# A change to a kernel

A Trainium2 kernel in raw Bass. Each change is traced through the code before it is run; then its result is given, and at the end why.

## The inputs

From the reference program:

~~~python
D_MODEL = 1024
BATCH = 1
SEQ = 512
DEPTH = 2
DEC_BATCH = 1
DEC_SEQ = 32
PAST_LEN = 1024
CHUNK = 64
POOL_WINDOWS = (2, 4, 8, 16)
POOL_GROUPS = len(POOL_WINDOWS)
POOL_WIDTH = D_MODEL // 2
POOL_GD = POOL_WIDTH // POOL_GROUPS
POOL_BUF = max(POOL_WINDOWS) - 1
RET_HEADS = 4
RET_DK = D_MODEL // 8
RET_DV = D_MODEL // 8
RET_WIDTH = RET_HEADS * RET_DV
N_BRANCH = 2
IN_WIDTH = POOL_WIDTH + 4 * RET_WIDTH + N_BRANCH * D_MODEL
D_FF = ((8 * D_MODEL // 3 + 127) // 128) * 128
N_MOD = 9
ROPE_BASE = 10000.0
EPS = 1e-6
kernel_name = "hybrid_pool_retention_streaming_step"
F32 = jnp.float32
_drawn_inputs = setup_inputs
def setup_inputs(seed: int = 0) -> dict:
    key = jax.random.key(seed)
    ks = jax.random.split(key, 24)
    D = D_MODEL
    def nrm(k, shape, s):
        return jax.random.normal(k, shape, jnp.float32) * s
    return {
        "x_prompt": nrm(ks[0], (BATCH, SEQ, D), 1.0),
        "x_sample": nrm(ks[1], (DEC_BATCH, DEC_SEQ, D), 1.0),
        "c_prompt": nrm(ks[2], (BATCH, D), 1.0),
        "c_sample": nrm(ks[3], (DEC_BATCH, D), 1.0),
        "cache_pool": nrm(ks[4], (DEPTH, DEC_BATCH, POOL_BUF, POOL_WIDTH), 1.0),
        "state_ret": nrm(ks[5], (DEPTH, DEC_BATCH, RET_HEADS, RET_DK, RET_DV), 0.3),
        "w_ada": nrm(ks[6], (DEPTH, D, N_MOD * D), 0.5 * D ** -0.5),
        "b_ada": nrm(ks[7], (DEPTH, N_MOD * D), 0.01),
        "norm_g": 1.0 + nrm(ks[8], (DEPTH, 3, D), 0.1),
        "w_up1": nrm(ks[9], (DEPTH, D, 2 * D_FF), D ** -0.5),
        "w_down1": nrm(ks[10], (DEPTH, D_FF, D), D_FF ** -0.5),
        "w_up2": nrm(ks[11], (DEPTH, D, 2 * D_FF), D ** -0.5),
        "w_down2": nrm(ks[12], (DEPTH, D_FF, D), D_FF ** -0.5),
        "w_in": nrm(ks[13], (DEPTH, D, IN_WIDTH), D ** -0.5),
        "pool_map": nrm(ks[14], (DEPTH, POOL_GROUPS, POOL_GD, POOL_GD), POOL_GD ** -0.5),
        "pool_scale": 1.0 + nrm(ks[15], (DEPTH, POOL_WIDTH), 0.1),
        "w_pool_out": nrm(ks[16], (DEPTH, POOL_WIDTH, D), POOL_WIDTH ** -0.5),
        "ret_gn": 1.0 + nrm(ks[17], (DEPTH, RET_WIDTH), 0.1),
        "w_ret_out": nrm(ks[18], (DEPTH, RET_WIDTH, D), RET_WIDTH ** -0.5),
        "w_o": nrm(ks[19], (DEPTH, D, D), D ** -0.5),
        "final_g": 1.0 + nrm(ks[20], (D,), 0.1),
    }
def setup_inputs(seed=0):
    import zlib
    import numpy as np
    out = dict(_drawn_inputs(seed))
    spreads = {}
    factors = {'ret_gn': 3.525}
    for name, (base, spread) in spreads.items():
        noise = np.random.default_rng([zlib.crc32(name.encode()), seed]).standard_normal(out[name].shape)
        drawn = base * np.exp(spread * noise) if base else spread * noise
        out[name] = __import__('jax').numpy.asarray(drawn.astype(out[name].dtype))
    for name, factor in factors.items():
        out[name] = (out[name] * factor).astype(out[name].dtype)
    return out
~~~

## The kernel

This version passes the check below. Parts that the changes do not touch are left out, as marked.

~~~python
from contextlib import ExitStack
import numpy as np
import concourse.bass as bass
from concourse import mybir
ALU = mybir.AluOpType
ACT = mybir.ActivationFunctionType
F32 = mybir.dt.float32
F32R = mybir.dt.float32r
P = 128
D = 1024
TP, TS = 512, 32
T = TP + TS
HT = T // 2
# ... lines 14 to 16 left out
HK = FF // P // 2
HEADS, DK = 4, 128
# ... lines 19 to 22 left out
SLOT = 2 * KD * P
# ... lines 24 to 29 left out
JB = TP // P
# ... lines 31 to 36 left out
K_ID, K_ONE, K_EPS, K_COS, K_SIN = 0, 128, 256, 258, 258 + T
K_MASK = K_SIN + T
K_XI = K_MASK + HEADS * TP
K_ZETA = K_XI + HEADS * TS
K_ZETAS = K_ZETA + HEADS * JB
K_GBLK = K_ZETAS + HEADS
K_INV = K_GBLK + HEADS
K_ALL = K_INV + GROUPS * 16
# ... lines 45 to 56 stand in the diff
        SLOTS[step_] = len(SLOTS) % 2
def moved(layer, stage):
    first, last = ((4, 16), (16, 24), (24, 36), (36, 36))[2 * layer + stage // 2]
# ... lines 60 to 65 left out
    def at(self, more=0):
        return self.n + more
    def step(self, k=1):
        self.n += k
def halves(ap):
    return ap.rearrange("p (h t) -> p h t", h=2)
def trunk_kernel(nc, x_prompt, x_sample, c_prompt, c_sample, cache_pool, state_ret, w_ada, b_ada,
# ... lines 73 to 76 left out
    with ctx:
        def sb(name, shape, dt=F32, stack=ctx):
            return stack.enter_context(nc.sbuf_tensor(name, [P, *shape], dt))
        def sem(name):
            return ctx.enter_context(nc.semaphore(name))
# ... lines 82 to 86 left out
        const = sb("const", [K_ALL])
# ... lines 88 to 94 left out
        s_old = sb("s_old", [HEADS, DK])
        s_new = [sb(f"s_new{p}", [2, DK]) for p in range(2)]
        tmp = sb("tmp", [2, T])
        rstd = sb("rstd", [T])
# ... lines 99 to 107 left out
        with ExitStack() as st:
            u_hi, u_lo = sb("u_hi", [HK, T], F32R, st), sb("u_lo", [HK, T], F32R, st)
            ada_raw = [sb(f"ada_raw{n}", [2, 512], stack=st) for n in range(RING)]
            ada_acc = [sb(f"ada_acc{n}", [2, 512], stack=st) for n in range(2)]
        with ExitStack() as st:
            q = sb("q", [HEADS, T], stack=st)
            with ExitStack() as st2:
                k = sb("k", [HEADS, T], stack=st2)
# ... lines 116 to 122 stand in the diff
                    first = sb("first", [16], stack=st3)
                    gn_sq = sb("gn_sq", [T], stack=st3)
                    masked_s = sb("masked_s", [TS], stack=st3)
                    q_xi = sb("q_xi", [TS], stack=st3)
                    pool_rows = sb("pool_rows", [2, 512], stack=st3)
                m_hi, m_lo = sb("m_hi", [KD // 2, T], F32R, st2), sb("m_lo", [KD // 2, T], F32R, st2)
            ry_hi, ry_lo = sb("ry_hi", [HEADS, T], F32R, st), sb("ry_lo", [HEADS, T], F32R, st)
        acc = ctx.enter_context(nc.psum_tensor("acc", [P, 4, 512], F32))
        ps_mod = ctx.enter_context(nc.psum_tensor("ps_mod", [P, 512], F32))
        ps_misc = ctx.enter_context(nc.psum_tensor("ps_misc", [P, 512], F32))
        ps_sum = ctx.enter_context(nc.psum_tensor("ps_sum", [P, 2, 512], F32))
        ident = const[:, K_ID:K_ID + P]
        cos, sin = const[:, K_COS:K_COS + T], const[:, K_SIN:K_SIN + T]
        eps = const[:, K_EPS:K_EPS + 1]
# ... lines 137 to 152 left out
        acc_ready = [sem(f"acc_ready{p}") for p in range(2)]
        acc_free = [sem(f"acc_free{p}") for p in range(2)]
# ... lines 155 to 169 left out
        halo_ready = sem("halo_ready")
        tails_t = sem("tails_t")
        tails_ok = sem("tails_ok")
        tails_out = sem("tails_out")
        doubled = sem("doubled")
        yp_ready = sem("yp_ready")
        sc_ready = sem("sc_ready")
        masked_ok = sem("masked_ok")
        y_ready = sem("y_ready")
        y_copied = sem("y_copied")
# ... lines 180 to 185 stand in the diff
        gated = sem("gated")
        out_copied = sem("out_copied")
        out_done = [sem(f"out_done{p}") for p in range(2)]
        dve_step = sem("dve_step")
        def pair_banks(p, columns=HT):
            return acc[:, 2 * p:2 * p + 2, 0:columns]
# ... lines 192 to 217 left out
        def tallies(count):
            return [Tally() for _ in range(count)]
        @block.sync
        def _(sp):
# ... lines 222 to 255 left out
            def layer_loads(layer):
# ... lines 257 to 267 left out
                for kind, n in MID:
                    slot = SLOTS.get((kind, n))
# ... lines 270 to 298 left out
            for t in range(TOK):
# ... lines 300 to 302 left out
                else:
                    sp.dma_start(y_sample[0], y_out[0:TS, t % 2, :]).then_inc(out_done[t % 2], 16)
# ... lines 305 to 307 left out
        def _(pool):
            rounded, squared, added = tallies(3)
            def odd_h(q):
                kk, half = q % KD, q // KD
                own = slice(half * HT, (half + 1) * HT)
# ... lines 313 to 316 left out
            def add_squares(first):
                squared.step(2)
                for n in range(1, KD - 1):
                    pool.wait_ge(x_squared, squared.at(n - 1))
                    if n >= 2:
                        pool.wait_ge(sq_added, added.at())
# ... lines 323 to 331 left out
            def window_sums(g, layer):
                pool.wait_ge(tails_ok, layer * 2 + (g // 2 + 1))
# ... lines 334 to 336 left out
                for n in range(g + 1):
# ... lines 338 to 340 left out
                    pool.tensor_tensor(dst[:, 2 * span - 1:PW], src[:, 2 * span - 1:PW], src[:, span - 1:PW - span],
                                       ALU.add).then_inc(doubled, 1)
# ... lines 343 to 345 left out
            def bring(layer, stage):
                for l, c in moved(layer, stage):
                    for kp in range(4):
                        slot = ada.n % RING
                        pool.wait_ge(ada_used, ada.at(1 - RING))
                        pool.dma_start(ada_raw[slot][:, :, :], ada_source(l, c, kp)).then_inc(ada_landed[slot], 16)
# ... lines 352 to 358 left out
                turn()
                bring(layer, 2)
                turn(last=layer == DEPTH - 1)
# ... lines 362 to 368 stand in the diff
                pe.wait_ge(w_split, unit.at(1))
                unit.step()
            def take(p):
                pe.wait_ge(acc_free[p], pairs[p].at(1))
            def done(p, ins):
                ins.then_inc(acc_ready[p], 1)
                pairs[p].step()
# ... lines 376 to 389 left out
            def unit_half(p, hf, bank, follow=False, second=False):
# ... lines 391 to 403 left out
                else:
                    for b in range(2):
                        if second and b:
                            begin_unit()
                        last = product(acc[:, 2 * bank + b, 0:HT], lambda a, kk: w[a][:, b, kk, :],
# ... lines 409 to 415 stand in the diff
                    take(hf)
                    for b in range(2):
                        last = product(acc[:, 2 * hf + b, 0:HT], lambda a, kk: w[a][:, b, kk, :],
                                       parts(h_hi, h_lo, hf), KD)
# ... lines 420 to 425 stand in the diff
                    return
                ada.step(4)
# ... lines 428 to 454 left out
            def column_sum(part, *hfs):
                src = (sq_sum, square_of(KD - 1))[part]
                if part == 0:
                    added.step(KD - 2)
                    pe.wait_ge(sq_added, added.at())
# ... lines 460 to 474 left out
            for kk in range(KD):
                p = kk % 2
                take(p)
                for b in range(JB):
                    pe.matmul(acc[:, 2 * p, b * P:(b + 1) * P], x_in[:, b, kk * P:(kk + 1) * P], ident,
                              is_transpose=True, start=True, stop=True)
                done(p, pe.matmul(acc[:, 2 * p + 1, 0:TS], x_in[0:TS, JB, kk * P:(kk + 1) * P], ident[0:TS, 0:TS],
                                  is_transpose=True, start=True, stop=True))
# ... lines 483 to 492 left out
            def ffn(todo):
                for half in range(2):
                    place = half * (2 * HK + KD) - 4
                    for n in range(HK):
                        if half == 0 and n == 0:
                            begin_unit()
                            unit_half(0, 0, 0, follow=True)
                            pe.wait_ge(second_begun, seconds.at(1))
# ... lines 501 to 509 left out
                    for n in range(KD):
# ... lines 511 to 513 left out
                        for hf in range(2):
                            last = product(acc[:, 2 * (n % 2) + hf, 0:HT], lambda a, kk: w[a][:, kk, :],
                                           parts(u_hi, u_lo, hf), HK,
                                           u_first + hf if n == 0 else None)
                            if half and n == KD - 1 and hf == 0:
                                done(1, last)
                                column_sum(0, 0, 1)
# ... lines 521 to 580 stand in the diff
                                     start=True, stop=True)
                last.then_inc(group_summed, 1)
            def middle():
                for kind, n in MID:
                    slot = SLOTS.get((kind, n))
                    if (kind, n) == MID[0]:
                        begin_unit()
                        seconds.step()
# ... lines 589 to 597 stand in the diff
                                                 pf[:, b, c0:c0 + HALO], ident, is_transpose=True, start=True,
                                                 stop=True)
                        last.then_inc(tails_t, 1)
                    elif kind == "v":
                        begin_unit()
                        w = w_view(slot, "p (k n) -> p k n", SLOT, k=KD)
                        for t in range(TOK):
                            p = (n * TOK + t) % 2
                            rows = P if t < JB else TS
                            take(p)
# ... lines 608 to 613 stand in the diff
                        for e in range(2):
                            g = 2 * n + e
                            yp_t.step()
                            pe.wait_ge(yp_ready, yp_t.at())
                            take(e)
                            for hf in range(2):
# ... lines 620 to 627 stand in the diff
                for mh in range(2):
                    def gate_out(i):
                        block_unit(0)
# ... lines 631 to 683 left out
            for t in range(TOK):
# ... lines 685 to 692 left out
                for kk in range(KD):
                    last = pe.matmul(acc[0:rows, 2 * p + kk // 4, (kk % 4) * P:(kk % 4 + 1) * P],
                                     x[:, kk, t * P:t * P + rows], ident, is_transpose=True, start=True, stop=True)
# ... lines 696 to 702 stand in the diff
            for p in range(2):
                act.sem_inc(s_out[p], 32)
            for p in range(2):
                act.sem_inc(acc_free[p], 1)
            act.dma_start(const[:, 0:K_COS], consts[:, 0:K_COS]).then_inc(ident_in, 16)
            act.dma_start(x_in[:, 0:JB, :], x_prompt[0].rearrange("(b p) f -> p b f", p=P)).then_inc(x_landed, 16)
            act.dma_start(x_in[0:TS, JB, :], x_sample[0]).then_inc(x_landed, 16)
            load_vectors(act, 1, rows_landed)
            layer_of = [0]
            groups, = tallies(1)
            def copy_row(c):
                act.wait_ge(ada_used, 4 * (c + 1))
                act.activation(mod_row[0:2, c, :], first_bank(c)[0:2, :], ACT.Copy).then_inc(row_copied, 1)
            def rest_of_const():
                act.dma_start(const[:, K_COS:K_ALL], consts[:, K_COS:K_ALL]).then_inc(const_in, 16)
            def split(p, n=SLOT):
                act.wait_ge(raw_landed[p], lands[p].at(1) * 32)
                act.activation(w_hi[p][:, 0:n], raw[p][:, 0:n], ACT.Copy).then_inc(w_rounded, 1)
                lands[p].step()
            def wait_group(p):
                act.wait_ge(acc_ready[p], pairs[p].at(1))
                pairs[p].step()
            def square(n, x_new, a=0, b=T):
                act.wait_ge(*x_new)
                if n >= 2:
                    act.wait_ge(sq_added, added.at(max(n - 2, 1)))
                act.activation(square_of(n)[:, a:b], x[:, n, a:b], ACT.Square).then_inc(x_squared, 1)
                if n == KD - 1 and b == T:
                    added.step(KD - 2)
            def norm_root(hf):
                norms.step()
                act.wait_ge(sums_ready, norms.at())
                act.activation(rstd[:, hf * HT:(hf + 1) * HT], ps_sum[:, hf, 0:HT], ACT.Sqrt, scale=1.0 / D, bias=eps)\
                    .then_inc(root_ok, 1)
            def round_h(s, q):
# ... lines 738 to 740 left out
                act.wait_ge(scaled, scale_t.at())
                for a, b, g in own_spans(half):
                    last = act.activation(h_hi[:, kk, a:b], to[:, a - half * HT:b - half * HT], ACT.Identity,
                                          bias=coef[:, s, 0, kk, g:g + 1], scale=1.0)
# ... lines 745 to 773 left out
            act.activation(c_silu[:, :], ps_mod[:, 0:2 * KD], ACT.Silu).then_inc(c_ok, 1)
# ... lines 775 to 779 left out
            for layer in range(DEPTH):
# ... lines 781 to 783 left out
                act.activation(cache_t[:, layer * R_CACHE:(layer + 1) * R_CACHE],
                               ps_sum[:, 1, o + R_ALL:o + R_ALL + R_CACHE], ACT.Copy).then_inc(rows_copied, 1)
# ... lines 786 to 791 left out
            def ffn(s, last_stage):
                def swish(p):
                    wait_group(p)
                    act.activation(acted[:, p, 0, :], acc[:, 2 * p, 0:HT], ACT.Silu).then_inc(acted_ok, 1)
                for half in range(2):
# ... lines 797 to 813 left out
                    split(half, W_DOWN)
                    for n in range(KD - half):
                        down_steps(n, n % 2, half == 1)
                        if half and n == 0:
                            act.activation(rstd[:, 0:1], eps, ACT.Sqrt)
# ... lines 819 to 841 stand in the diff
                    if kind == "qk":
                        for hf in range(2):
                            wait_group(hf)
                            z = tmp[:, hf, :].rearrange("p (a t) -> p a t", a=2)
# ... lines 846 to 869 stand in the diff
                                                  ps_misc[0:HALO, s * 256:(s + 1) * 256], ACT.Copy)
                        last.then_inc(tails_ok, 1)
                        if n == 1:
                            act.wait_ge(tails_ok, pf_t.at())
                            for s, out in enumerate((pool_prompt, pool_sample)):
                                act.dma_start(out.rearrange("l a t f -> t l (a f)")[:, layer_of[0], :],
                                              pool_rows[0:HALO, s, :]).then_inc(tails_out, 16)
                    elif kind == "map":
                        for e in range(2):
                            wait_group(e)
# ... lines 880 to 896 stand in the diff
                            if n:
# ... lines 898 to 903 stand in the diff
                    def gate_out(i):
                        for hf in range(2):
                            wait_group(hf)
                            act.activation(acted[:, hf, :, :], pair_banks(hf), ACT.Tanh, scale=0.5)\
                                .then_inc(acc_free[hf], 1)
# ... lines 909 to 928 left out
            for layer in range(DEPTH):
# ... lines 930 to 944 left out
                act.wait_ge(tails_out, layer * 32 + 64)
# ... lines 946 to 949 left out
            for t in range(TOK):
# ... lines 951 to 954 left out
                act.activation(y_out[0:rows, p, :].rearrange("p (b n) -> p b n", b=2), acc[0:rows, 2 * p:2 * p + 2, :],
                               ACT.Copy).then_inc(out_copied, 1)
            act.wait_ge(tails_out, 32 * DEPTH + 32)
            for p in range(2):
                act.wait_ge(s_out[p], 64 * DEPTH + 32)
# ... lines 960 to 966 stand in the diff
                ins.then_inc(dve_step, 1)
                steps.step()
            def settled():
                dve.wait_ge(dve_step, steps.at())
# ... lines 971 to 974 left out
            def two_parts(hi, lo, src, done):
                step(dve.tensor_copy(hi, src))
                settled()
                dve.tensor_tensor(lo, src, f(hi), ALU.subtract).then_inc(done, 1)
            def freed(p):
                dve.wait_ge(acc_free[p], pairs[p].at(1))
            def split(p, n=SLOT):
# ... lines 982 to 984 left out
            def ada_rows(todo, place):
# ... lines 986 to 988 left out
                slot, to = ada.n % RING, ada_acc[n % 2]
                dve.wait_ge(ada_landed[slot], 16 * (ada.n // RING + 1 - (DIRECT - slot + RING - 1) // RING))
                if kp == 0 and chunk.n >= 2:
                    dve.wait_ge(mods_summed, chunk.at(-1))
                if kp:
                    dve.wait_ge(ada_used, ada.n)
                for e in range(2):
                    for g in range(2):
# ... lines 997 to 1000 left out
                        if e:
                            dve.wait_ge(dve_step, steps.at(-1))
# ... lines 1003 to 1041 left out
            def reciprocal_root(hf):
                norms.step()
                dve.wait_ge(root_ok, norms.at())
                step(dve.reciprocal(rstd[:, cols(hf)], rstd[:, cols(hf)]))
                settled()
            def make_h(s, half, after=None):
                def scale(q):
# ... lines 1049 to 1080 left out
            def half_x(hf, s):
                dve.wait_ge(acc_ready[1], pair1.at(1))
# ... lines 1083 to 1088 left out
                last.then_inc(acc_free[1], 1)
# ... lines 1090 to 1115 left out
            def update_x(n, p, s):
                dve.wait_ge(acc_ready[p], pairs[p].at(1))
# ... lines 1118 to 1122 left out
                last.then_inc(acc_free[p], 1)
            dve.wait_ge(ident_in, 16)
            dve.tensor_copy(ones[:, :], const[:, K_ONE:K_ONE + P]).then_inc(ones_ok, 1)
# ... lines 1126 to 1128 left out
            for kk in range(KD):
                p = kk % 2
                dve.wait_ge(acc_ready[p], pairs[p].at(1))
                pairs[p].step()
                dve.tensor_copy(x[:, kk, 0:TP], acc[:, 2 * p, :])
                dve.tensor_copy(x[:, kk, TP:T], acc[:, 2 * p + 1, 0:TS]).then_inc(acc_free[p], 1)
            ada.step(DIRECT)
            def ffn(s, todo, last_stage):
                def evict(n, hf, p):
                    u_t.step()
                    dve.wait_ge(acted_ok, u_t.at())
                    dve.tensor_tensor(prod[:, p, 0, :], acted[:, p, 0, :], acc[:, 2 * p + 1, 0:HT],
                                      ALU.mult).then_inc(acc_free[p], 1)
# ... lines 1142 to 1147 left out
                for half in range(2):
                    place = half * (2 * HK + KD) - 4
# ... lines 1150 to 1178 left out
            def window_means(g, b):
                w = WINDOWS[g]
                sums_t.step(g + 1)
                dve.wait_ge(doubled, sums_t.at())
                src, other = win[g % 2], win[(g + 1) % 2]
                step(dve.tensor_tensor(first[:, :], src[:, HALO:HALO + 16],
                                       const[:, K_INV + 16 * g:K_INV + 16 * g + 16], ALU.mult))
                for a, n, c in ((HALO, TP, 0), (S0, TS, TP)):
                    step(dve.scalar_tensor_tensor(other[:, c:c + n], src[:, a:a + n], 1.0 / w, pf[:, b, a:a + n],
                                                  ALU.mult, ALU.subtract))
                settled()
# ... lines 1190 to 1215 stand in the diff
                        split(n)
                    if kind == "qk":
                        for hf in range(2):
# ... lines 1219 to 1221 left out
                            for a, (dst, scale) in enumerate(((q, 1.0), (k, DK ** -0.5))):
                                step(dve.scalar_tensor_tensor(dst[:, n, cols(hf)], acc[:, 2 * hf + a, 0:HT], scale,
                                                              cos[:, cols(hf)], ALU.mult, ALU.mult))
                                step(dve.scalar_tensor_tensor(z[:, a], z[:, a], scale, sin[:, cols(hf)],
                                                              ALU.mult, ALU.mult))
                            settled()
                            for a, dst in enumerate((q, k)):
# ... lines 1229 to 1237 stand in the diff
                            dve.wait_ge(tails_t, tails.at())
                        step(dve.memset(pf[:, :, 0:HALO], 0.0))
                        cache = cache_t[:, :].rearrange("p (l t g) -> p l g t", l=DEPTH, g=GROUPS)
                        for b in range(2):
                            last = dve.tensor_copy(pf[:, b, HALO + TP:S0], cache[:, layer, 2 * n + b, :])
# ... lines 1243 to 1248 stand in the diff
                        for e in range(2):
                            g = 2 * n + e
# ... lines 1251 to 1266 stand in the diff
                        settled()
                        step(dve.tensor_tensor(q[:, n, :], q[:, n, :], rstd[:, :], ALU.mult))
# ... lines 1269 to 1274 stand in the diff
                            freed(hf)
                            for b in range(2):
                                hd = 2 * n + b
                                last = dve.scalar_tensor_tensor(q[:, hd, cols(hf)], q[:, hd, cols(hf)],
                                                                vec_t[:, bass.ds(layer * R_ALL + (R_GN + hd), 1)],
# ... lines 1280 to 1282 left out
                    elif kind == "ret":
                        dve.wait_ge(gated, gated_t.at())
                        for hd in (2 * n, 2 * n + 1):
                            two_parts(ry_hi[:, hd, :], ry_lo[:, hd, :], q[:, hd, :], side_ready)
                for mh in range(2):
                    def gate_out(i):
# ... lines 1289 to 1291 left out
                        for hf in range(2):
                            dve.wait_ge(acc_ready[hf], pairs[hf].at(1))
                            pairs[hf].step()
                            dve.scalar_tensor_tensor(prod[:, hf, :, :], acted[:, hf, :, :], 1.0, pair_banks(hf),
                                                     ALU.add, ALU.mult).then_inc(acc_free[hf], 1)
# ... lines 1297 to 1313 left out
            for layer in range(DEPTH):
                turn(0, None if layer == 0 else 2)
                ffn(0, moved(layer, 0), False)
                turn(1, 0)
                make_h(1, 1, lambda q: split_second() if q == KD + 4 else None)
                if layer == 0:
                    dve.wait_ge(const_in, 16)
                middle(layer)
                turn(2, 1)
                ffn(2, moved(layer, 2), layer == DEPTH - 1)
                tails.step()
            half_x(0, 2)
            reciprocal_root(0)
            half_x(1, 2)
            for half in range(2):
                if half:
                    reciprocal_root(1)
                for kk in range(KD):
                    dve.scalar_tensor_tensor(x[:, kk, cols(half)], x[:, kk, cols(half)], vec_t[:, R_FG + kk:R_FG + kk + 1],
                                             rstd[:, cols(half)], ALU.mult, ALU.mult).then_inc(h_ready[0], 1)
# ... lines 1334 to 1339 left out
def constants():
# ... lines 1341 to 1347 left out
    out[:, K_COS:K_COS + T] = np.tile(np.cos(ang), (2, 1))
# ... lines 1349 to 1378 left out
~~~

## The check

Each version is built for the chip and then run in the instruction-level simulator with its race detector on. The run must end, and the outputs must be finite and agree with the reference within bounds. A version can fail by a data race, a semaphore race, a deadlock, NaN or inf, wrong values, a read of memory that it has not written, or a refusal by the build. The simulator fills memory that was never written with NaN and refuses most reads of bytes that still belong to an earlier tile.

## Change 1, to the kernel above

~~~diff
--- before.py
+++ after.py
@@ -45,12 +45,15 @@
 RING = 3
 DIRECT = 16
 FIRST_RING = 5
-MID = (("pool", 0), ("w", 0), ("qk", 0), ("w", 1), ("win", 0), ("win", 1), ("v", 0), ("w", 0), ("qk", 1),
-       ("head", 0), ("w", 1), ("split", 0), ("pool", 1), ("mean", 0), ("w", 0), ("qk", 2), ("var", 0), ("head", 1),
-       ("w", 1), ("norm", 0), ("split", 1), ("win", 2), ("v", 1), ("mean", 1), ("w", 0), ("qk", 3), ("var", 1),
-       ("head", 2), ("w", 1), ("norm", 1), ("split", 2), ("win", 3), ("g", 0), ("mean", 2), ("map", 0),
-       ("var", 2), ("w", 0), ("head", 3), ("w", 1), ("gate", 0), ("norm", 2), ("split", 3), ("g", 1), ("ret", 0),
-       ("mean", 3), ("w", 0), ("map", 1), ("var", 3), ("w", 1), ("norm", 3), ("gate", 1), ("ret", 1))
+MID = (("pool", 0), ("w", 0), ("qk", 0), ("tail", 0), ("w", 1), ("win", 0), ("qk", 1), ("sc", 0), ("w", 0), ("win", 1),
+       ("v", 0), ("val", 0), ("sc", 1), ("w", 1), ("qk", 2), ("state", 0), ("val", 1), ("w", 0), ("pool", 1), ("sc", 2),
+       ("w", 1), ("state", 1), ("norm", 0), ("qk", 3), ("w", 0), ("tail", 1), ("v", 1), ("val", 2), ("sc", 3), ("w", 1),
+       ("g", 0), ("norm", 1), ("win", 2), ("w", 0), ("state", 2), ("val", 3), ("gate", 0), ("map", 0), ("w", 1),
+       ("win", 3), ("g", 1), ("norm", 2), ("mean", 3), ("w", 0), ("map", 1), ("w", 1), ("state", 3), ("var", 3),
+       ("norm", 3), ("gate", 1), ("ret", 0), ("ret", 1))
+INNER = {("qk", 2): ("mean", 0), ("pool", 1): ("var", 0), ("qk", 3): ("mean", 1), ("v", 1): ("var", 1),
+         ("g", 0): ("mean", 2), ("g", 1): ("var", 2)}
+MASKED = (0, TP, 2 * TP - P, 3 * TP - 3 * P, 4 * TP - 6 * P)
 SLOTS = {}
 for step_ in MID:
     if step_[0] in ("qk", "v", "pool", "map", "g"):
@@ -116,7 +119,7 @@
                 v = sb("v", [TOK, HEADS * DK], stack=st2)
                 yp_hi, yp_lo = sb("yp_hi", [GROUPS, T], F32R, st2), sb("yp_lo", [GROUPS, T], F32R, st2)
                 with ExitStack() as st3:
-                    masked = sb("masked", [2, TP], stack=st3)
+                    masked = sb("masked", [MASKED[JB]], stack=st3)
                     kz = sb("kz", [TOK, DK], stack=st3)
                     pf = sb("pf", [2, PW], stack=st3)
                     win = [sb(f"win{n}", [PW], stack=st3) for n in range(2)]
@@ -180,6 +183,10 @@
         s_landed = sem("s_landed")
         s_out = [sem(f"s_out{p}") for p in range(2)]
         gn_squared = sem("gn_squared")
+        kt_ready = sem("kt_ready")
+        kz_ok = sem("kz_ok")
+        state_ready = sem("state_ready")
+        state_ok = sem("state_ok")
         group_summed = sem("group_summed")
         group_read = sem("group_read")
         side_ready = sem("side_ready")
@@ -362,7 +369,7 @@
         @block.tensor
         def _(pe):
             unit, ada, pair0, pair1, squares, h0, h1, u_t, tails, yp_t, mask_t, y_t, gn_t, side_t, layers, \
-                seconds, added = tallies(17)
+                seconds, added, heads, kz_t = tallies(19)
             pairs, hs = (pair0, pair1), (h0, h1)
             mm = pe.matmul
             def begin_unit():
@@ -409,7 +416,7 @@
                                        parts(h_hi, h_lo, hf), KD)
                 done(bank, last)
             layers_begun = [0]
-            def block_unit(p, place=None):
+            def block_unit(p, place=None, between=None):
                 begin_unit()
                 w = w_view(p, "p (b k n) -> p b k n", SLOT, b=2, k=KD)
                 for hf in range(2):
@@ -420,6 +427,8 @@
                     done(hf, last)
                     if place is not None:
                         mods(place[0], place[1] + hf)
+                    if hf == 0 and between is not None:
+                        group_sum(*between)
             def mods(todo, place):
                 n, behind = divmod(place - LATE - 3, 4)
                 if behind or not 0 <= n < len(todo):
@@ -521,60 +530,59 @@
                                 column_sum(1, 0)
                         done(n % 2, last)
                         mods(todo, place + n)
-            def head(hd):
+            def scores(hd):
+                def score(b, out):
+                    return pe.matmul(out, k[:, hd, b * P:(b + 1) * P], q[:, hd, b * P:TP], start=True, stop=True)
+                pe.wait_ge(tails_ok, tails.at())
+                score(1, ps_misc[:, 0:TP - P])
+                score(3, ps_misc[:, TP - P:TP]).then_inc(sc_ready, 1)
+                pe.wait_ge(state_ok, heads.at())
+                score(0, ps_mod[:, :]).then_inc(sc_ready, 1)
+                pe.wait_ge(y_copied, y_t.at(1))
+                pe.wait_ge(group_read, gn_t.at())
+                for b in range(JB):
+                    last = pe.matmul(ps_sum[:, 0, b * P:(b + 1) * P], k[:, hd, b * P:(b + 1) * P], ident,
+                                     is_transpose=True, start=True, stop=True)
+                last.then_inc(kt_ready, 1)
+                pe.matmul(ps_sum[0:TS, 1, 320:320 + P], k[:, hd, TP:T], ident, is_transpose=True, start=True, stop=True)
+                score(2, ps_sum[:, 1, 0:2 * P])
+                pe.matmul(ps_sum[0:TS, 1, 256:256 + TS], k[:, hd, TP:T], q[:, hd, TP:T], start=True, stop=True)\
+                    .then_inc(sc_ready, 1)
+                mask_t.step(JB + 2)
+                kz_t.step()
+            def values(hd):
                 own = slice(hd * DK, (hd + 1) * DK)
-                take(0)
-                pe.wait_ge(acc_free[1], pair1.at(0))
-                for b in range(JB):
-                    pe.matmul(acc[:, 0, b * P:(b + 1) * P], k[:, hd, b * P:(b + 1) * P], ident,
-                              is_transpose=True, start=True, stop=True)
-                done(0, pe.matmul(acc[0:TS, 1, 0:P], k[:, hd, TP:T], ident, is_transpose=True, start=True, stop=True))
-                bank = (ps_mod, ps_misc)
-                def scores(b):
-                    pe.matmul(bank[b % 2][:, 0:TP - b * P], k[:, hd, b * P:(b + 1) * P], q[:, hd, b * P:TP],
-                              start=True, stop=True).then_inc(sc_ready, 1)
-                def values(b):
-                    mask_t.step()
-                    pe.wait_ge(masked_ok, mask_t.at())
-                    pe.matmul(ps_sum[:, 0, b * P:TP], v[:, b, own], masked[:, b % 2, 0:TP - b * P],
-                              start=(b == 0), stop=(b == JB - 1))
                 if hd == 0:
                     layers.step()
                     pe.wait_ge(s_landed, layers.at() * 16)
-                scores(0)
-                if hd < 2:
-                    tails.step()
-                    pe.wait_ge(tails_ok, tails.at())
-                scores(1)
-                pe.wait_ge(y_copied, y_t.at(1))
+                for p in range(2):
+                    pe.wait_ge(acc_free[p], v_copied[p])
+                pe.wait_ge(kz_ok, kz_t.at())
+                pe.wait_ge(masked_ok, mask_t.at())
                 pe.wait_ge(group_read, gn_t.at())
-                values(0)
-                scores(2)
-                values(1)
-                scores(3)
-                values(2)
-                pe.matmul(ps_sum[0:TS, 1, 0:TS], k[:, hd, TP:T], q[:, hd, TP:T], start=True, stop=True)\
-                    .then_inc(sc_ready, 1)
-                values(3)
-                mask_t.step(2)
-                pe.wait_ge(masked_ok, mask_t.at())
-                pe.matmul(ps_sum[:, 1, 64:64 + TS], v[0:TS, JB, own], masked_s[0:TS, :], start=True, stop=False)
-                pe.matmul(ps_sum[:, 1, 64:64 + TS], s_old[:, hd, :], q_xi[:, :], start=False, stop=True)\
+                for b in range(JB):
+                    pe.matmul(ps_sum[:, 0, b * P:TP], v[:, b, own], masked[:, MASKED[b]:MASKED[b + 1]],
+                              start=(b == 0), stop=(b == JB - 1))
+                pe.matmul(ps_sum[:, 1, 288:288 + TS], v[0:TS, JB, own], masked_s[0:TS, :], start=True, stop=False)
+                pe.matmul(ps_sum[:, 1, 288:288 + TS], s_old[:, hd, :], q_xi[:, :], start=False, stop=True)\
                     .then_inc(y_ready, 1)
                 y_t.step()
-                pe.wait_ge(acc_free[0], pair0.at(1))
-                take(1)
                 for b in range(JB):
-                    pe.matmul(acc[:, 2, 0:DK], kz[:, b, :], v[:, b, own], start=(b == 0), stop=(b == JB - 1))
-                done(1, pe.matmul(acc[:, 3, 0:DK], kz[0:TS, JB, :], v[0:TS, JB, own], start=True, stop=True))
+                    pe.matmul(ps_mod[:, 0:DK], kz[:, b, :], v[:, b, own], start=(b == 0), stop=(b == JB - 1))
+                pe.matmul(ps_mod[:, DK:2 * DK], kz[0:TS, JB, :], v[0:TS, JB, own], start=True, stop=True)\
+                    .then_inc(state_ready, 1)
+                heads.step()
+            v_copied = [0, 0]
             def group_sum(kind, hd):
                 gn_t.step()
                 if kind == "mean":
-                    pe.wait_ge(y_copied, y_t.at(1))
                     src = q[:, hd, :]
                 else:
                     pe.wait_ge(gn_squared, gn_t.at() // 2)
                     src = gn_sq[:, :]
+                pe.wait_ge(y_copied, y_t.at(1))
+                pe.wait_ge(kz_ok, kz_t.at())
+                pe.wait_ge(masked_ok, mask_t.at())
                 pe.wait_ge(group_read, gn_t.at(-1))
                 for hf in range(2):
                     last = pe.matmul(ps_sum[:, hf, 0:HT], const[:, K_ONE:K_ONE + P], src[:, cols(hf)],
@@ -589,9 +597,13 @@
                         unit_half(slot, 0, 0, follow=True)
                         unit_half(slot, 1, 1, follow=True)
                     elif kind in ("qk", "g", "pool"):
-                        block_unit(slot)
+                        block_unit(slot, between=INNER.get((kind, n)))
                     if kind == "pool":
-                        pe.wait_ge(acc_free[1], pair1.at(1))
+                        pf_full = pair1.at(1)
+                    elif kind == "tail":
+                        tails.step()
+                        pe.wait_ge(acc_free[1], pf_full)
+                        pe.wait_ge(masked_ok, mask_t.at())
                         for s, c0 in enumerate((HALO + TP - HALO, PW - HALO)):
                             for b in range(2):
                                 last = pe.matmul(ps_misc[0:HALO, (2 * s + b) * P:(2 * s + b + 1) * P],
@@ -608,6 +620,9 @@
                             done(p, product(acc[0:rows, 2 * p, 0:256],
                                             lambda a, kk: (h_hi, h_lo)[a][:, kk, t * P:t * P + rows],
                                             lambda b, kk: w[b][:, kk, :], KD))
+                            if t == 2 and (kind, n) in INNER:
+                                group_sum(*INNER[kind, n])
+                        v_copied[:] = pair0.at(1), pair1.at(1)
                     elif kind == "map":
                         begin_unit()
                         w = w_view(slot, "p (g n) -> p g n", 2 * P, g=2)
@@ -620,8 +635,10 @@
                                 last = product(acc[:, 2 * e + hf, 0:HT], lambda a, kk: w[a][:, e, :],
                                                lambda b, kk: (yp_hi, yp_lo)[b][:, g, cols(hf)], 1)
                             done(e, last)
-                    elif kind == "head":
-                        head(n)
+                    elif kind == "sc":
+                        scores(n)
+                    elif kind == "val":
+                        values(n)
                     elif kind in ("mean", "var"):
                         group_sum(kind, n)
                 side_t.step(4 + 4)
@@ -696,7 +713,7 @@
                 done(p, last)
         @block.scalar
         def _(act):
-            land0, land1, pair0, pair1, norms, added, scale_t, pf_t, y_t, gated_t, gn_t = tallies(11)
+            land0, land1, pair0, pair1, norms, added, scale_t, pf_t, y_t, gated_t, sc_t, kz_t, heads = tallies(13)
             pairs, lands = (pair0, pair1), (land0, land1)
             act.sem_inc(y_copied, 1)
             act.sem_inc(tails_out, 32)
@@ -819,23 +836,40 @@
                         if not (half == 1 and last_stage and n >= KD - 2):
                             split((half + 1 + n) % 2, W_DOWN if n + 2 < KD else SLOT)
             def middle():
-                def head(hd):
-                    wait_group(0)
+                def weighted_keys(hd):
+                    sc_t.step(3)
+                    kz_t.step()
+                    act.wait_ge(kt_ready, kz_t.at())
                     for b in range(JB):
-                        act.activation(kz[:, b, :], acc[:, 0, b * P:(b + 1) * P], ACT.Copy,
+                        act.activation(kz[:, b, :], ps_sum[:, 0, b * P:(b + 1) * P], ACT.Copy,
                                        scale=const[:, K_ZETA + hd * JB + b:K_ZETA + hd * JB + b + 1])
-                    act.activation(kz[0:TS, JB, :], acc[0:TS, 1, 0:P], ACT.Copy,
-                                   scale=const[0:TS, K_ZETAS + hd:K_ZETAS + hd + 1]).then_inc(acc_free[0], 1)
+                    act.wait_ge(sc_ready, sc_t.at())
+                    act.activation(kz[0:TS, JB, :], ps_sum[0:TS, 1, 320:320 + P], ACT.Copy,
+                                   scale=const[0:TS, K_ZETAS + hd:K_ZETAS + hd + 1]).then_inc(kz_ok, 1)
+                def result(hd):
                     y_t.step()
                     act.wait_ge(y_ready, y_t.at())
                     act.activation(q[:, hd, 0:TP], ps_sum[:, 0, :], ACT.Copy)
-                    act.activation(q[:, hd, TP:T], ps_sum[:, 1, 64:64 + TS], ACT.Copy).then_inc(y_copied, 1)
-                    pairs[1].step()
-                    act.wait_ge(acc_free[1], pair1.at(1))
+                    act.activation(q[:, hd, TP:T], ps_sum[:, 1, 288:288 + TS], ACT.Copy).then_inc(y_copied, 1)
+                def state_out(hd):
+                    heads.step()
+                    act.wait_ge(state_ok, heads.at())
                     act.dma_start(ret_prompt.rearrange("l a h p n -> p l (a h) n")[:, layer_of[0], hd, :],
                                   s_new[hd % 2][:, 0, :]).then_inc(s_out[hd % 2], 16)
                     act.dma_start(ret_sample.rearrange("l a h p n -> p l (a h) n")[:, layer_of[0], hd, :],
                                   s_new[hd % 2][:, 1, :]).then_inc(s_out[hd % 2], 16)
+                def group_step(kind, n):
+                    groups.step()
+                    if kind == "mean":
+                        act.wait_ge(group_read, groups.at())
+                        act.activation(gn_sq[:, :], q[:, n, :], ACT.Square).then_inc(gn_squared, 1)
+                    else:
+                        act.wait_ge(group_summed, groups.at())
+                        act.activation(halves(rstd[:, :]), ps_sum[:, :, 0:HT], ACT.Sqrt, scale=1.0 / DK, bias=eps)\
+                            .then_inc(group_read, 1)
+                def inner(kind, n):
+                    if (kind, n) in INNER:
+                        group_step(*INNER[kind, n])
                 for kind, n in MID:
                     if kind == "w":
                         split(n)
@@ -846,24 +880,30 @@
                             act.activation(z[64:128], acc[0:64, 2 * hf:2 * hf + 2, 0:HT], ACT.Copy)
                             act.activation(z[0:64], acc[64:128, 2 * hf:2 * hf + 2, 0:HT], ACT.Copy)\
                                 .then_inc(swapped, 1)
+                            if hf == 0:
+                                inner(kind, n)
                     elif kind == "v":
                         for t in range(TOK):
                             p, rows = (n * TOK + t) % 2, (P if t < JB else TS)
                             wait_group(p)
                             act.activation(v[0:rows, t, n * 256:(n + 1) * 256], acc[0:rows, 2 * p, 0:256], ACT.Copy)\
                                 .then_inc(acc_free[p], 1)
+                            if t == 2:
+                                inner(kind, n)
                     elif kind == "pool":
-                        pf_t.step()
-                        act.wait_ge(halo_ready, pf_t.at())
+                        act.wait_ge(halo_ready, pf_t.at(1))
                         for hf in range(2):
                             wait_group(hf)
                             if hf == 0:
                                 act.activation(pf[:, :, HALO:HALO + HT], pair_banks(0), ACT.Copy)\
                                     .then_inc(acc_free[0], 1)
+                                inner(kind, n)
                             else:
                                 act.activation(pf[:, :, HALO + HT:HALO + TP], acc[:, 2:4, 0:TP - HT], ACT.Copy)
                                 act.activation(pf[:, :, S0:PW], acc[:, 2:4, TP - HT:HT], ACT.Copy)\
                                     .then_inc(acc_free[1], 1)
+                    elif kind == "tail":
+                        pf_t.step()
                         act.wait_ge(tails_t, pf_t.at())
                         for s in range(2):
                             last = act.activation(pool_rows[0:HALO, s, n * 256:(n + 1) * 256],
@@ -880,17 +920,14 @@
                             act.activation(halves(map_tile(2 * n + e)), pair_banks(e), ACT.Copy,
                                            scale=vec_t[:, bass.ds(layer_of[0] * R_ALL + (R_PS + 2 * n + e), 1)])\
                                 .then_inc(acc_free[e], 1)
-                    elif kind == "head":
-                        head(n)
-                    elif kind == "mean":
-                        groups.step()
-                        act.wait_ge(group_read, groups.at())
-                        act.activation(gn_sq[:, :], q[:, n, :], ACT.Square).then_inc(gn_squared, 1)
-                    elif kind == "var":
-                        groups.step()
-                        act.wait_ge(group_summed, groups.at())
-                        act.activation(halves(rstd[:, :]), ps_sum[:, :, 0:HT], ACT.Sqrt, scale=1.0 / DK, bias=eps)\
-                            .then_inc(group_read, 1)
+                    elif kind == "sc":
+                        weighted_keys(n)
+                    elif kind == "val":
+                        result(n)
+                    elif kind == "state":
+                        state_out(n)
+                    elif kind in ("mean", "var"):
+                        group_step(kind, n)
                     elif kind == "g":
                         for hf in range(2):
                             wait_group(hf)
@@ -898,6 +935,8 @@
                                 act.wait_ge(gated, gated_t.at(1))
                                 gated_t.step()
                             act.activation(acted[:, hf, :, :], pair_banks(hf), ACT.Silu).then_inc(acc_free[hf], 1)
+                            if hf == 0:
+                                inner(kind, n)
                 gated_t.step(2)
                 act.wait_ge(gated, gated_t.at())
                 for mh in range(2):
@@ -960,7 +999,7 @@
         @block.vector
         def _(dve):
             unit, ada, pair0, pair1, norms, h_t, odd_t, rounded_t, u_t, swap_t, tails, mask_t, sc_t, y_t, \
-                gn_t, sq_t, sums_t, gated_t, steps, chunk = tallies(20)
+                heads, sq_t, sums_t, gated_t, steps, chunk = tallies(20)
             pairs = (pair0, pair1)
             groups, = tallies(1)
             def step(ins):
@@ -1190,26 +1229,42 @@
                 step(dve.tensor_tensor(other[:, 0:16], first[:, :], pf[:, b, HALO:HALO + 16], ALU.subtract))
                 settled()
                 two_parts(yp_hi[:, g, :], yp_lo[:, g, :], other[:, 0:T], yp_ready)
-            def head(hd, layer):
-                for b in range(JB):
+            def masks(hd):
+                def mask(b, scores):
+                    n = TP - b * P
+                    dve.tensor_tensor(masked[:, MASKED[b]:MASKED[b + 1]], const[:, K_MASK + hd * TP:K_MASK + hd * TP + n],
+                                      scores, ALU.mult).then_inc(masked_ok, 1)
+                def scored():
                     sc_t.step()
                     dve.wait_ge(sc_ready, sc_t.at())
-                    n = TP - b * P
-                    dve.tensor_tensor(masked[:, b % 2, 0:n], const[:, K_MASK + hd * TP:K_MASK + hd * TP + n],
-                                      (ps_mod, ps_misc)[b % 2][:, 0:n], ALU.mult).then_inc(masked_ok, 1)
-                sc_t.step()
-                dve.wait_ge(sc_ready, sc_t.at())
+                scored()
+                mask(1, ps_misc[:, 0:TP - P])
+                mask(3, ps_misc[:, TP - P:TP])
+                scored()
+                mask(0, ps_mod[:, :])
+                scored()
+                mask(2, ps_sum[:, 1, 0:2 * P])
                 dve.tensor_tensor(masked_s[0:TS, :], const[0:TS, K_MASK + hd * TP:K_MASK + hd * TP + TS],
-                                  ps_sum[0:TS, 1, 0:TS], ALU.mult).then_inc(masked_ok, 1)
+                                  ps_sum[0:TS, 1, 256:256 + TS], ALU.mult).then_inc(masked_ok, 1)
                 dve.tensor_tensor(q_xi[:, :], q[:, hd, TP:T], const[:, K_XI + hd * TS:K_XI + (hd + 1) * TS],
                                   ALU.mult).then_inc(masked_ok, 1)
-                pair0.step()
-                dve.wait_ge(acc_ready[1], pair1.at(1))
-                pair1.step()
+            def new_state(hd, layer):
+                heads.step()
+                dve.wait_ge(state_ready, heads.at())
                 dve.wait_ge(s_out[hd % 2], layer * 64 + (32 * (hd // 2) + 32))
                 dve.scalar_tensor_tensor(s_new[hd % 2][:, 1, :], s_old[:, hd, :], const[:, K_GBLK + hd:K_GBLK + hd + 1],
-                                         acc[:, 3, 0:DK], ALU.mult, ALU.add)
-                dve.tensor_copy(s_new[hd % 2][:, 0, :], acc[:, 2, 0:DK]).then_inc(acc_free[1], 1)
+                                         ps_mod[:, DK:2 * DK], ALU.mult, ALU.add)
+                dve.tensor_copy(s_new[hd % 2][:, 0, :], ps_mod[:, 0:DK]).then_inc(state_ok, 1)
+            def group_step(kind, n):
+                groups.step()
+                if kind == "mean":
+                    dve.wait_ge(group_summed, groups.at())
+                    y = halves(q[:, n, :])
+                    dve.scalar_tensor_tensor(y, ps_sum[:, :, 0:HT], -1.0 / DK, y, ALU.mult, ALU.add)\
+                        .then_inc(group_read, 1)
+            def inner(kind, n):
+                if (kind, n) in INNER:
+                    group_step(*INNER[kind, n])
             def middle(layer):
                 for kind, n in MID:
                     if kind == "w":
@@ -1229,9 +1284,12 @@
                                 last = dve.tensor_tensor(dst[:, n, cols(hf)], dst[:, n, cols(hf)], z[:, a], ALU.add)
                             last.then_inc(acc_free[hf], 1)
                             pairs[hf].step()
+                            if hf == 0:
+                                inner(kind, n)
                     elif kind == "v":
                         for t in range(TOK):
                             pairs[(n * TOK + t) % 2].step()
+                        inner(kind, n)
                     elif kind == "pool":
                         if n:
                             tails.step()
@@ -1243,6 +1301,7 @@
                         last.then_inc(halo_ready, 1)
                         for p in range(2):
                             pairs[p].step()
+                        inner(kind, n)
                     elif kind == "win":
                         window_means(n, n % 2)
                     elif kind == "map":
@@ -1251,16 +1310,12 @@
                             pairs[e].step()
                             freed(e)
                             two_parts(yp_hi[:, g, :], yp_lo[:, g, :], map_tile(g), side_ready)
-                    elif kind == "head":
-                        head(n, layer)
-                    elif kind == "mean":
-                        groups.step()
-                        dve.wait_ge(group_summed, groups.at())
-                        y = halves(q[:, n, :])
-                        dve.scalar_tensor_tensor(y, ps_sum[:, :, 0:HT], -1.0 / DK, y, ALU.mult, ALU.add)\
-                            .then_inc(group_read, 1)
-                    elif kind == "var":
-                        groups.step()
+                    elif kind == "sc":
+                        masks(n)
+                    elif kind == "val":
+                        new_state(n, layer)
+                    elif kind in ("mean", "var"):
+                        group_step(kind, n)
                     elif kind == "norm":
                         dve.wait_ge(group_read, groups.at())
                         step(dve.reciprocal(rstd[:, :], rstd[:, :]))
@@ -1269,6 +1324,7 @@
                     elif kind == "g":
                         for hf in range(2):
                             pairs[hf].step()
+                        inner(kind, n)
                     elif kind == "gate":
                         settled()
                         for hf in range(2):
~~~

### Trace

1. Hunks in order.
 - `MID` is reordered, `head` splits into `sc`/`val`/`state`, `tail` leaves `pool`, and `INNER` and `MASKED` are new.
 - `masked` goes from 1024 to 1280 fp32 per partition.
 - Semaphores `kt_ready`, `kz_ok`, `state_ready` and `state_ok` are added.
 - PE: `block_unit` gains `between`; `scores` uses `ps_misc`, `ps_mod` and both `ps_sum` banks; `values` uses `ps_sum` and `ps_mod`; `group_sum` gains waits; `tail` becomes a step; `v_copied` is added.
 - ACT: `weighted_keys`, `result`, `state_out`, `group_step` and `inner`; `pf_t.step()` moves to `tail`.
 - DVE: `masks`, `new_state`, `group_step` and `inner`; the head's `pairs` steps go.

2. Weight slots. The weighted steps run pool0, qk0, qk1, v0, qk2, pool1, qk3, v1, g0, map0, g1, map1, so slots alternate 0,1,0,1. The `w` entries also alternate 0,1 and number 12. Each follows the unit that last used its slot: w0 after pool0 feeds qk1, w1 after qk0 feeds v0, and the last w1 follows map1. Slots agree.

3. Removed `acc` use. Old heads stepped pair0 and pair1 once each on PE (two `done`), on ACT (`wait_group(0)`, `pairs[1].step()`) and on DVE. All three lose both, so the printed counts stay level.

4. Are q and k written before `scores`? The old `take(0)` is gone. Before sc0, qk1's `take(0)` and `take(1)` wait for qk0's two DVE `acc_free` increments, which sit on the last q/k add. sc1 has v0 in between, sc2 has pool1, and sc3 has v1 starting at p=(5+0)%2=1; each takes both pairs. Closed.

5. Counts per head. `sc_ready` rises after score 3, score 0 and the sample score: 3. DVE calls `scored()` three times; ACT does `sc_t.step(3)`. `masked_ok` rises 4+1+1=6 and PE does `mask_t.step(JB + 2)`=6. `MASKED` is 0,512,896,1152,1280, giving widths 512,384,256,128, which match `TP - b * P`. The mask's first write covers every column read.

6. PSUM placement. `ps_misc` holds 384+128 columns, `ps_mod` 512, `ps_sum` bank 0 four 128-wide transposes. Bank 1 has 0:256, 256:288, 288:320 and 320:448, with no overlap. The several `start=True` groups are each complete before the next; the Trainium skill's PSUM page says that flag clears bits and not data. In `values` the accumulation at 288:320 is two adjacent matmuls, and bank 0 gets only b=0 with start. The state sum at `ps_mod` 0:128 finishes before 128:256 starts.

7. Reuse of `masked`, `kz` and `q_xi`. DVE and ACT write head hd+1 only after `sc_ready` or `kt_ready` from `scores(hd+1)`, which PE issues after `values(hd)`. PE matmuls complete in program order, as the TensorE page states, so the reads are over. `ps_mod`: score 0 waits `state_ok` ≥ heads, hence DVE has read the earlier state. `ps_sum`: `scores` waits `y_copied` and `group_read`; `values` waits `kz_ok`, `masked_ok` and `group_read`.

8. Do ACT and DVE meet in a bank? After the third `sc_ready`, DVE reads `ps_sum[:, 1, 0:2 * P]` and `ps_sum[0:TS, 1, 256:...]`, and ACT reads `ps_sum[0:TS, 1, 320:320 + P]`. Nothing orders these. The bytes are disjoint and both are reads, so no value depends on the order in a memory model. The PSUM page nevertheless says read against read in one bank and quadrant raises a collision on silicon. Whether the simulator's detector counts two reads is not shown. This stays open.

9. Tails. PE `tail` waits `pf_full`, so ACT's last `pf` copy is done, and `masked_ok` for `ps_misc`. `scores` waits `tails_ok`. In `pool`, ACT uses `pf_t.at(1)`: pool0 asks 1, pool1 asks 2, and `tail` steps afterwards. DVE's pool1 waits for `tails_t` ≥ 1 before its memset, and win0 and win1 precede it on DVE. Ordered.

10. Group sums. The order on all engines is mean0 (qk2), var0 (pool1), mean1 (qk3), var1 (v1), mean2 (g0), var2 (g1), mean3, var3. PE's `gn_t` runs 1..8; `gn_squared` needs 1,2,3,4. For mean0, `y_copied` must reach 2 and val0 precedes qk2 on ACT. For var2 it must reach 5 and val3 precedes g1. No cycle appears: `inner` on ACT follows hf 0, and DVE releases hf 0 before its own `inner`.

11. `rstd`: var2 on ACT against norm1 on DVE, since mean2's `group_read` now fires before norm1? ACT's g1 waits `gated` from gate0, and gate0 follows norm1 on DVE with `settled()`. Ordered. For norm0 and norm2 the next mean stands after them on DVE, and PE's following var needs that mean's `group_read`.

12. State. `state_out` waits `state_ok`; `new_state(2)` waits `s_out[0]` ≥ 64 in layer 0, supplied by state 0, which ACT reaches before val2. `v_copied` guards v: val0 uses v0's counts, val2 v1's. PE's later `ps_mod` writers follow `side_ready`, which DVE reaches after `new_state(3)`.

13. map0 now precedes win3. `yp_ready` ≥ 2 comes from win0 and win1, so PE proceeds. ACT's map1 follows mean3's `group_read` ≥ 7, which is after DVE's map0. Where `map_tile` lives is left out; a place in `win` would matter, and nothing printed says so.

14. Space. `masked` grows by 1024 bytes; the total cannot be formed from the printed lines. The four added semaphores are small against the 256 on the core, of which some are reserved.

15. Weighing. No certain fault was found in counts, order or values. The riskiest new access is the pair of bank-1 reads in step 8: PE's writes there are closed by `pe.wait_ge(kz_ok, kz_t.at())` and `pe.wait_ge(masked_ok, mask_t.at())`, but the two readers are not ordered. If read pairs are counted, the failure is a bank conflict. The forecast is a pass, with that as the main doubt.

Verdict before the run: it passes the check (chance of passing: 62 in 100).

### Result

The version failed with a data race.

~~~text
PsumBankConflict: PSUM bank conflict (core 0): Activation READ(ps_sum) and the earlier DVE READ(ps_sum) both use PSUM bank 7, partitions 0-31, and nothing orders them: the earlier instruction is DVE instruction #569 and engine Activation is only synchronized with DVE instructions through #545.
Prior Instruction I-23706 : DVE TensorTensor out=[dt.float32@masked_s_set:[[32, 32], [1, 32]]] in=[dt.float32@const_set+1346:[[3610, 32], [1, 32]], dt.float32@ps_sum_set+768:[[1024, 32], [1, 32]]] op=AluOpType.mult  update:S[masked_ok]++1
Current Instruction I-21201 : ACT Activation wait:S[sc_ready]>=3 out=[dt.float32@kz_set+512:[[640, 32], [1, 128]]] in=[dt.float32@ps_sum_set+832:[[1024, 32], [1, 128]], 0, dt.float32@const_set+3538:[[3610, 32], [1, 1]], 0] func=ActivationFunctionType.Copy  update:S[kz_ok]++1
~~~

## Trying a fix

Step 8 found it: the Activation READ of `ps_sum[0:TS, 1, 320:320 + P]` (offset 832) and DVE instruction #569, reading offset 768 for `masked_s`, meet in PSUM bank 7, partitions 0-31. Both wait only on `sc_ready`. ACT must also wait for the head's six `masked_ok` increments, covering DVE's 0:256 read too.

~~~diff
--- before.py
+++ after.py
@@ -845,4 +845,5 @@
                                        scale=const[:, K_ZETA + hd * JB + b:K_ZETA + hd * JB + b + 1])
                     act.wait_ge(sc_ready, sc_t.at())
+                    act.wait_ge(masked_ok, kz_t.at() * (JB + 2))
                     act.activation(kz[0:TS, JB, :], ps_sum[0:TS, 1, 320:320 + P], ACT.Copy,
                                    scale=const[0:TS, K_ZETAS + hd:K_ZETAS + hd + 1]).then_inc(kz_ok, 1)
~~~

The wait asks 6 for the first head and 6 more for each later one, matching PE's `mask_t`. DVE's `masks(hd)` needs `sc_ready` and earlier ACT work only, so no cycle appears. The next head's increments follow `values`, which waits for `kz_ok`, so the count is ordered. PSUM placement and space stay as they are. The remaining risk is a second fault the first one hid, such as the place of `map_tile` or a left-out wait in the later stages. Chance of passing: 71 in 100.

The patched version failed with a data race.

~~~text
RaceCondition: Single-core race (core 0)
WRITE(ada_acc1) without proper synchronization with prior op READ(pool_rows) that updates tails_out to 48, but this WRITE only waited on tails_out >= 0. The prior op is SDMA packets on HWDGE queue of Activation (qActDynamicHW) engines 0,1,2,3,4,5,6,7,8,9,10,11,12,13,14 (#14 on engine 0).
Prior Instruction I-21279 : ACT DMACopy wait:S[tails_ok]>=2 out=[dt.float32@out_2_set:[[512, 15], [1, 512]]] in=[dt.float32@pool_rows_set:[[1024, 15], [1, 512]]] queue=qActDynamicHW mode=Copy oob_is_err=True cce_op=AluOpType.bypass single_packet=False ant_dge_precooked=True  update:S[tails_out]+=16
[cut]
~~~

### A second try, on top of the first

The bank conflict is gone; a fault it hid shows. ACT's first `tail` 1 DMA, taking `tails_out` to 48, reads `pool_rows` while `ada_acc1` is written on overlaid bytes with `tails_out` >= 0 waited. The message is cut before the writer; printed code writes `ada_acc` on DVE, in `ada_rows`. Formerly DVE's head 3 waited for `s_out[1]` from head 1, whose DMAs followed these on ACT's queue; a later packet's write comes after an earlier one's read in each ring, so that likely ordered it. The new `MID` puts `("state", 1)` before `("tail", 1)`, so `new_state(3)` proves nothing. DVE must wait for both DMAs, 32 + 32 = 64, after `middle(layer)`, likely before the first such write. `s_new` keeps its `s_out` waits.

~~~diff
--- before.py
+++ after.py
@@ -1377,4 +1377,5 @@
                     dve.wait_ge(const_in, 16)
                 middle(layer)
+                dve.wait_ge(tails_out, layer * 32 + 64)
                 turn(2, 1)
                 ffn(2, moved(layer, 2), layer == DEPTH - 1)
~~~

DVE now passes only when both `pool_rows` reads of the layer are done: 64, then 96, the same counts that ACT waits for. ACT issues layer 1's two DMAs after its own wait for 64, so no increment races with this wait. The DMAs need nothing from DVE beyond `middle`, so no cycle appears, and no space is added. The main risk is another ordering lost in the new `MID`, on left-out lines. Chance of passing: 80 in 100.

The patched version passed the check.

The first run removes the bank conflict and the second removes the `pool_rows` race; the patched version was not run on a chip. Both waits cure. The first holds ACT's copy of the sample keys behind all six of the head's DVE products, `q_xi` among them, though only the reads of bank 1 of `ps_sum` needed ordering; the four copies before it still wait only for `kt_ready`. The second holds DVE after each `middle(layer)` until both row DMAs land. That this comes before the first `ada_acc` write rested on left-out lines.

## Why change 1 failed

Two rules decide the case. The first stands on the Trainium skill's PSUM page: two engines in one bank and quadrant at once collide, reads against reads included, and disjoint columns do not help. Before the change ACT took the transposed sample keys from `acc[0:TS, 1, 0:P]`, so it and DVE's sample score read different banks.

The second is that a DMA's read of SBUF lasts until something proves it finished. Tensors of successive stacks share bytes, so the next tensor's writer needs that proof. The DMA's own full count gives it; so does the completion of a later DMA that writes on every ring the first one used, which was likely the earlier protection, by accident of the order in `MID`.

On a chip the conflict could also go wrong: the page measured ScalarE-read with VectorE-read raising the error on 20 of 20 executes, with wrong data mostly returned. This kernel on a chip is not run.

The trace in hindsight. Step 8 found the very pair and that nothing orders it, then left it open: "Whether the simulator's detector counts two reads is not shown." It cited the page's rule for reads against reads, but its "no value depends on the order in a memory model" left out that the page also covers disjoint columns and reports wrong data for colliding readers. Step 15 named the unordered readers as the main doubt and still forecast a pass, which was wrong.

Step 9 closed the tails with "Ordered" without following the DMAs out of `pool_rows`, and step 14 weighed the size of the stacks, not which tensors share their bytes. Step 12 followed the `s_out` waits for `s_new` only. The move of `("tail", 1)` behind `("state", 1)` was visible in the diff, so the lost order could have been asked about.

Step 15 is right that `kz_ok` and `masked_ok` order PE's writes after both readers.

To carry over. When a change leaves PSUM accesses of two different engines unordered, compare bank and 32-partition quadrant, not columns: in the same bank and quadrant even two reads are a conflict. When it reorders steps that issue DMAs, ask for each DMA which wait proves its read finished before the bytes are reused.
